# A change to a kernel

A Trainium2 kernel in raw Bass. Each change is traced through the code before it is run; then its result is given, and at the end why.

## The inputs

From the reference program:

~~~python
D_MODEL = 2048
BATCH = 1
SEQ = 256
DEPTH = 2
HEAD_DIM = 128
MIX_WIDTH = 2048
Q_BLOCK = 128
ROPE_THETA = 10000.0
EPS = 1e-6
MASKED = -1e30
FORCED = 1e9
NSA_HEADS = 8
NSA_KV_GROUPS = 2
NSA_CMP_LEN = 32
NSA_CMP_STRIDE = 16
NSA_CMP_HIDDEN = 256
NSA_SEL_LEN = 64
NSA_SEL_TOPN = 16
NSA_WINDOW = 512
DIFF_HEADS = 4
DIFF_QK_DIM = 64
DIFF_V_DIM = 128
DSA_HEADS = 12
DSA_KV_HEADS = 4
IDX_HEADS = 16
IDX_DIM = 64
DSA_TOPK_MAX = 256
MEM_HEADS = 4
MEM_LEN = 256
EVEN_SPLITS = (
    NSA_HEADS * HEAD_DIM,
    6 * NSA_KV_GROUPS * HEAD_DIM,
    NSA_HEADS * 3,
    NSA_HEADS * HEAD_DIM,
    DIFF_HEADS * 2 * DIFF_QK_DIM,
    DIFF_HEADS * 2 * DIFF_QK_DIM,
    DIFF_HEADS * DIFF_V_DIM,
    DIFF_HEADS * DIFF_V_DIM,
    MEM_HEADS * HEAD_DIM,
    MEM_HEADS * HEAD_DIM,
)
EVEN_IN = sum(EVEN_SPLITS)
ODD_IN = sum(ODD_SPLITS)
N_MIXERS = 2
N_ATTN_LAYERS = (DEPTH + N_MIXERS - 1) // N_MIXERS
N_RNN_LAYERS = DEPTH // N_MIXERS
GRID_W = 64
N_KV_HEADS = 4
CONV_W = 4
def setup_inputs(seed=0):
    out = dict(first_inputs(seed))
    for name, value in second_inputs(seed + 1).items():
        if name != "x":
            out[name + "_2"] = value
    return out
def setup_inputs(seed=0):
    import zlib
    import numpy as np
    out = dict(_drawn_inputs(seed))
    spreads = {}
    factors = {'mem_norm_gain': 8.0,
     'mem_qk_gain': 8.0,
     'nsa_qk_gain': 8.0,
     'diff_qk_gain': 4.472,
     'diff_lambda': 5.586,
     'diff_subln_gain': 4.977,
     'dsa_qk_gain': 8.0,
     'norm_mix_2': 3.554,
     'norm_ffn_2': 2.804,
     'attn_q_gain_2': 8.0,
     'attn_k_gain_2': 8.0,
     'rnn_b_a_2': 49.386,
     'rnn_b_i_2': 36.29,
     'rnn_conv_b_2': 3.407}
    for name, (base, spread) in spreads.items():
        noise = np.random.default_rng([zlib.crc32(name.encode()), seed]).standard_normal(out[name].shape)
        drawn = base * np.exp(spread * noise) if base else spread * noise
        out[name] = __import__('jax').numpy.asarray(drawn.astype(out[name].dtype))
    for name, factor in factors.items():
        out[name] = (out[name] * factor).astype(out[name].dtype)
    return out
~~~

## The kernel

This version passes the check below. Parts that the changes do not touch are left out, as marked.

~~~python
import math
from contextlib import ExitStack
import numpy as np
import concourse.bass as bass
import concourse.mybir as mybir
F32 = mybir.dt.float32
F32R = mybir.dt.float32r
BF16 = mybir.dt.bfloat16
ACT = mybir.ActivationFunctionType
ALU = mybir.AluOpType
AX = mybir.AxisListType.X
P = 128
T = 256
MT = T // P
D = 2048
# ... lines 16 to 18 left out
DH = 128
NSA_H, NSA_G = 8, 2
NSA_R = NSA_H // NSA_G
DIFF_H, DIFF_D = 4, 64
MEM_H = 4
DSA_H, DSA_G = 12, 4
# ... lines 25 to 27 left out
CMP_LEN, CMP_STRIDE, CMP_HID = 32, 16, 256
NCMP = (T - CMP_LEN) // CMP_STRIDE + 1
D_FF = 5632
FT = D_FF // P
CHUNK = 512
RAW = 4
GRAN = 2048
HALF = GRAN // 2
HL = 4
RNN_BLOCKS, RNN_W = 8, 256
# ... lines 38 to 43 left out
GROW = dict(mem=0, nsa=512, diff=1024, subln=1152, dsa=1280, aq=1536, ak=1664, lam=1792)
GROWS = 2048
GC_NORM, GC_MEM, GC_MIX, GC_FFN, GC_N = 0, 32, 48, 80, 112
RC_CONVW, RC_CONVB, RC_BA, RC_BI, RC_LAM, RC_N = 0, 64, 80, 112, 144, 176
CT = {}
# ... lines 49 to 52 left out
    CT[_name] = _at
    _at += _n
CT_N = _at
# ... lines 56 to 81 left out
class Signal:
    def __init__(self, ctx, nc, name, step=1):
        self.sem = ctx.enter_context(nc.semaphore(name))
        self.base = 0
        self.step = step
    def at(self, n):
        return (self.base + n) * self.step
    def advance(self, n):
        self.base += n
    def mark(self):
        return Mark(self.sem, self.base, self.step)
class Mark:
    def __init__(self, sem, base, step):
        self.sem, self.base, self.step = sem, base, step
    def at(self, n):
        return (self.base + n) * self.step
class Chain:
    def __init__(self, ctx, nc, name):
        self.sem = ctx.enter_context(nc.semaphore(name))
        self.count = 0
# ... lines 102 to 107 left out
def build(nc, i, out):
    ctx = ExitStack()
    with ctx:
# ... lines 111 to 115 left out
        def take(name, shape, dt=F32, offset=None):
            size = int(np.prod(shape[1:])) * mybir.dt.size(dt) if hasattr(mybir.dt, "size") else int(np.prod(shape[1:])) * (2 if dt == BF16 else 4)
            off = place[0] if offset is None else offset
            t = nc.alloc_sbuf_tensor_at(name, shape, dt, offset=off)
            if offset is None:
                place[0] += (size + 31) // 32 * 32
            return t, off
        e.X, _ = take("resid", [P, MT, D])
        e.AH, a_off = take("act_hi", [P, KT, T], F32R)
        e.AL, _ = take("act_lo", [P, KT, T], F32R)
        e.RAW = [take(f"weights{s}", [P, GRAN])[0] for s in range(RAW)]
# ... lines 127 to 131 left out
        e.PR, p_off = take("proj", [P, MT, EVEN_IN])
        e.KV, _ = take("mem_kv", [P, 2, MT, 1024])
        kv_off = _
        e.CT, _ = take("shape_consts", [P, CT_N])
        e.G, _ = take("gain_rows", [P, GROWS])
        e.GC, _ = take("gain_cols", [P, GC_N])
        e.RC, _ = take("rnn_cols", [P, RC_N])
        e.PET, _ = take("cmp_pos_cols", [P, 64])
        e.W2, _ = take("cmp_w2", [P, 2, 2, DH])
        e.STAT, _ = take("stats", [P, 512])
        e.HSQ, e_off = take("head_squares", [P, MT * CHUNK])
        e.KCT, _ = take("cmp_k_t", [P, 64])
        e.VC, _ = take("cmp_v", [64, DH])
        e.CB, _ = take("causal_bf16", [P, P], BF16)
        e.IB, _ = take("ident_bf16", [P, P], BF16)
        e.NB, nb_off = take("topk_bias_bf16", [P, MT, T], BF16)
        e.LAM, _ = take("lambda", [P, 8])
# ... lines 149 to 156 stand in the diff
        e.QT, _ = take("heads_t", [P, 32, T], F32, a_off)
        e.HT, _ = take("ffn_hidden_t", [P, FT, T], F32, p_off)
        e.GATE, _ = take("ffn_gate", [P, MT, CHUNK], F32, p_off + FT * T * 4)
        e.HID, _ = take("ffn_hidden", [P, MT, CHUNK], F32, p_off + FT * T * 4 + MT * CHUNK * 4)
        e.HH, _ = take("ffn_hidden_hi", [P, 4, T], F32R, a_off)
        e.HLO, _ = take("ffn_hidden_lo", [P, 4, T], F32R, a_off + 4096)
        e.XY, _ = take("rnn_xy", [P, MT, 2 * D], F32, p_off)
        e.XBT, _ = take("rnn_xb_t", [P, KT, T], F32, p_off + 32768)
        e.XC, _ = take("rnn_conv", [P, KT, T], F32, a_off)
        e.HF, _ = take("rnn_forward", [P, KT, T], F32, a_off + 16384)
        e.RA, _ = take("rnn_decay", [P, KT, T], F32, p_off)
        e.RTH = [take(f"rnn_gate{h}", [P, KT, T], F32, off)[0] for h, off in enumerate((w_off, p_off + 16384))]
        e.RIX = [take(f"rnn_input{h}", [P, KT, T], F32, off)[0] for h, off in enumerate((w_off + 16384, p_off + 32768))]
        e.RSQ, _ = take("rnn_decay_squared", [P, 2, 2, T], F32, p_off + 49152)
        e.YBT, _ = take("rnn_gelu_t", [P, KT, T], F32, kv_off)
        e.PS = ctx.enter_context(nc.psum_tensor("psum", [P, 8, 512], F32))
        e.JUNK, _ = take("squares", [P, 1, D], BF16, e_off)
# ... lines 174 to 176 left out
        e.s_used = Signal(ctx, nc, "s_used")
# ... lines 178 to 186 left out
        e.s_turned = Signal(ctx, nc, "s_turned")
        e.s_ahi = Signal(ctx, nc, "s_ahi")
# ... lines 189 to 204 left out
        e.s_setup = Signal(ctx, nc, "s_setup")
# ... lines 206 to 216 left out
        e.s_radicand = Signal(ctx, nc, "s_radicand")
        e.s_rooted = Signal(ctx, nc, "s_rooted")
# ... lines 219 to 235 stand in the diff
        flow = Flow(e)
        flow.add(Gemm, evac="resid", prep=gated)
        flow.add(Gemm, evac="proj", prep=Norm(e, e.X[:], GC_NORM + KT, lead=CHUNK_LEAD), post=odd_heads(e))
        flow.emit()
        gated = odd_mixer(e)
        flow = Flow(e)
        flow.add(Gemm, evac="resid", prep=gated)
        flow.add(Gemm, evac="proj", prep=Norm(e, e.X[:], GC_MIX, lead=CHUNK_LEAD), post=gqa_heads(e))
        flow.emit()
        turned = gqa_mixer(e)
        flow = Flow(e)
        flow.add(Gemm, evac="resid", prep=turned)
        flow.add(FfnUp, prep=Norm(e, e.X[:], GC_FFN, lead=CHUNK_LEAD))
        flow.add(FfnDown)
        flow.add(Gemm, evac="xy", prep=Norm(e, e.X[:], GC_MIX + KT, lead=HALF_LEAD))
        flow.emit()
        rnn_mixer(e)
        flow = Flow(e)
        flow.add(Gemm, evac="resid")
        flow.add(FfnUp, prep=Norm(e, e.X[:], GC_FFN + KT, lead=CHUNK_LEAD))
# ... lines 256 to 266 stand in the diff
    gate, up, down = [], [], []
    for layer in range(2):
        gate.append(dense(i["ffn_w_gate_2"][layer], D_FF))
        up.append(dense(i["ffn_w_up_2"][layer], D_FF))
# ... lines 271 to 277 stand in the diff
    queue += [dense(i["w_out"][0], D), dense(i["odd_w_in"][0], ODD_IN), dense(i["w_out"][1], D)]
    queue += [dense(i["attn_w_qkv_2"][0], 3072), dense(i["attn_w_o_2"][0], D)]
# ... lines 280 to 283 left out
def load(e, sp, g, dst, src, k=None):
    slot = k
    free = (g - RAW + 1) * 2
    if not isinstance(g, int) or free > 0:
        sp.wait_ge(e.s_lo.sem, free)
    sp.dma_start(dst, src).then_inc(e.s_load[slot].sem, 16)
def rnn_granule(e, g8, wa, wi):
    return [w[d, g8].rearrange("(i p) j -> p i j", p=P) for w in (wa, wi) for d in range(2)]
def prefetch(e, sp):
    if not e.queue:
        return
    gm, g0 = e.queue[0], e.gran
    for q in range(4):
        if "rnn" in gm:
            sp.wait_ge(e.s_lo.sem, (g0 + q - RAW + 1) * 2)
            for part, src in enumerate(rnn_granule(e, q, *gm["rnn"])):
# ... lines 300 to 308 stand in the diff
    for s in (e.s_hi, e.s_used, e.s_lo):
        s.advance(2 * n)
# ... lines 311 to 315 left out
class Flow:
    def __init__(self, e):
        self.e, self.stages = e, []
    def add(self, kind, **args):
        prev = self.stages[-1] if self.stages else None
        stage = kind(self.e, prev, **args)
        if prev is not None:
            prev.next = stage
        self.stages.append(stage)
# ... lines 325 to 328 left out
            def _(sp):
                for stage in self.stages:
                    stage.sync(sp)
                prefetch(e, sp)
            @block.scalar
            def _(act):
                for stage in self.stages:
                    stage.scalar(act)
            @block.vector
            def _(dve):
                for stage in self.stages:
                    stage.vector(dve)
            @block.gpsimd
            def _(pool):
                for stage in self.stages:
                    stage.pool(pool)
            @block.tensor
            def _(pe):
                for stage in self.stages:
                    stage.tensor(pe)
class Stage:
    def __init__(self, e, prev, granules, prep=None):
        self.e, self.prev, self.next, self.prep = e, prev, None, prep
        self.g0, self.granules = e.gran, granules
        self.hi, self.lo, self.used = e.s_hi.mark(), e.s_lo.mark(), e.s_used.mark()
        self.load = [s.mark() for s in e.s_load]
        if prep is not None:
            prep.follow(prev)
        end_granules(e, granules)
    def fetched(self, j):
        return self.prev is None and isinstance(j, int) and j < 4
    def split_hi(self, act, j, slot, rounds, n=GRAN):
        e = self.e
        act.wait_ge(self.load[slot].sem, self.load[slot].at(rounds))
        for b in range(2):
            free = self.used.at(j * 2 + b - HL + 1)
            if not isinstance(j, int) or free > 0:
                act.wait_ge(self.used.sem, free)
            e.nc.scalar.activation(e.WH[(2 * slot + b) % HL][:, 0:n // 2], e.RAW[slot][:, b * n // 2:(b + 1) * n // 2],
                                   ACT.Copy).then_inc(self.hi.sem, 1)
    def split_lo(self, dve, j, slot, n=GRAN):
        e = self.e
        for b in range(2):
            s = (2 * slot + b) % HL
# ... lines 373 to 378 stand in the diff
        pass
# ... lines 380 to 393 stand in the diff
        if prep is not None:
            prep.end()
        if post is not None:
            post.end()
    def banks(self, c):
        at = 2 * ((self.first_bank + c) % 2)
        return slice(at, at + 2)
    def ready(self):
        return [(self.evac.sem, self.evac.at(q + 1)) for q in range(4)]
    def sync(self, sp):
# ... lines 404 to 409 stand in the diff
        e, w = self.e, self.widths[c]
        eng.wait_ge(self.used.sem, self.used.at(c * 8 + 8))
        src = e.PS[:, self.banks(c), 0:w]
        if self.kind in ("proj", "xy", "kv"):
# ... lines 414 to 428 stand in the diff
        if self.kind != "resid":
            self.evacuate(act, self.last)
# ... lines 431 to 433 left out
    def scalar(self, act):
        mine = self.kind != "resid"
        prep, post = self.prep, self.post
        for c, w in enumerate(self.widths):
            for q in range(4):
# ... lines 439 to 446 left out
                    prep.after_hi(act, q)
                if c > 0 and post is not None:
# ... lines 449 to 454 stand in the diff
                for q in range(4):
                    post.scalar(act, self.last, q)
    def vector(self, dve):
        mine = self.kind == "resid"
        prep, post = self.prep, self.post
        for c, w in enumerate(self.widths):
            for q in range(4):
# ... lines 462 to 469 left out
                    prep.after_lo(dve, q)
                if post is not None:
# ... lines 472 to 477 stand in the diff
                for q in range(4):
# ... lines 479 to 485 stand in the diff
        e, prep = self.e, self.prep
        if prep is not None:
            prep.before_tensor(pe)
        for c, w in enumerate(self.widths):
            banks = self.banks(c)
# ... lines 491 to 497 stand in the diff
                    wh, wl = (x[(2 * q + b) % HL][:, 0:2 * w].rearrange("p (k n) -> p k n", n=w) for x in (e.WH, e.WL))
# ... lines 499 to 505 left out
                    last.then_inc(self.used.sem, 1)
                if c == 0 and prep is not None:
# ... lines 508 to 565 stand in the diff
                             (GROW["nsa"], DH, DH ** -0.5), (GROW["diff"], DIFF_D, DIFF_D ** -0.5),
                             (GROW["dsa"], DH, DH ** -0.5), (GROW["aq"], DH, DH ** -0.5),
                             (GROW["subln"], DH, 1.0 - LAMBDA_INIT)):
                ch(dve, nc.vector.tensor_scalar(e.G[:, at:at + n], e.G[:, at:at + n], float(f), None, ALU.mult))
# ... lines 570 to 583 stand in the diff
        self.final = prev.ready()
        self.out = e.s_out.mark()
        e.s_out.advance(4)
    def sync(self, sp):
        e = self.e
        dst = e.out[0].rearrange("(m p) d -> p m d", p=P)
        for q in range(4):
            cols = slice(q * CHUNK, (q + 1) * CHUNK)
            sp.wait_ge(*self.final[q])
            sp.dma_start(dst[:, :, cols], e.X[:, :, cols]).then_inc(self.out.sem, 16)
        sp.wait_ge(self.out.sem, self.out.at(4))
    def scalar(self, act):
        self.prev.carry_scalar(act)
    def vector(self, dve):
        self.prev.carry_vector(dve)
# ... lines 599 to 609 stand in the diff
    def __init__(self, e, tile, lead=None):
        self.e, self.tile, self.lead = e, tile, lead
        self.banks = tuple(range(8)) if lead is None else lead.banks
        self.turned, self.ahi, self.alo = e.s_turned.mark(), e.s_ahi.mark(), e.s_alo.mark()
        self.final = None
# ... lines 615 to 619 left out
    def turn(self, pe, q):
# ... lines 621 to 632 left out
    def before_tensor(self, pe):
# ... lines 634 to 647 stand in the diff
            self.turn_hi(act, self.lead.late_halves[q])
    def early_hi(self, act, q):
# ... lines 650 to 656 stand in the diff
            self.turn_lo(dve, self.lead.late_halves[q])
# ... lines 658 to 660 left out
    def pool(self, pool):
        pass
    def turn_hi(self, act, q):
        e = self.e
        for b in (2 * q, 2 * q + 1):
            act.wait_ge(self.turned.sem, self.turned.at(b + 1))
            src = e.PS[:, self.banks[b], :]
# ... lines 668 to 674 left out
    def turn_lo(self, dve, q):
        e = self.e
        for b in (2 * q, 2 * q + 1):
            dve.wait_ge(self.ahi.sem, self.ahi.at(b + 1))
            src = e.PS[:, self.banks[b], :]
# ... lines 680 to 691 left out
class Norm(Turn):
# ... lines 693 to 699 stand in the diff
    def ready(self, pe, k):
        if k % 4 == 0:
            pe.wait_ge(*self.final[k // 4])
    def after_hi(self, act, q):
# ... lines 704 to 710 stand in the diff
                act.wait_ge(self.square.sem, self.square.at(m))
            e.nc.scalar.activation(e.JUNK[:, 0, :], self.src[:, m, :], ACT.Square, accum_out=self.ss[:, m:m + 1]).then_inc(self.square.sem, 1)
# ... lines 713 to 715 left out
    def after_lo(self, dve, q):
        super().after_lo(dve, q)
        e = self.e
        if q == 3:
            dve.wait_ge(self.square.sem, self.square.at(MT))
            e.nc.vector.tensor_scalar(self.ms, self.ss, 1.0 / D, EPS, ALU.mult, ALU.add).then_inc(self.mean.sem, 1)
# ... lines 722 to 727 left out
class Gated(Turn):
    def __init__(self, e, parts):
        tiles = [val + t * P for val, gate, w in parts for t in range(w // P)]
        super().__init__(e, lambda k, m: e.PR[:, m, tiles[k]:tiles[k] + P])
        self.gate, self.pooled = e.s_gate.mark(), e.s_pool.mark()
        self.pieces = [(val + t, gate + t) for val, gate, w in parts for t in range(0, w, CHUNK)]
# ... lines 734 to 739 left out
    def apply(self, eng, piece, signal):
# ... lines 741 to 743 left out
        eng.tensor_tensor(y, y, e.PR[:, :, gate:gate + CHUNK], ALU.mult).then_inc(signal.sem, 1)
    def pool(self, pool):
        self.apply(self.e.nc.gpsimd, len(self.pieces) - 1, self.pooled)
# ... lines 747 to 751 left out
    def end(self):
        super().end()
# ... lines 754 to 773 stand in the diff
            for job in jobs:
# ... lines 775 to 780 left out
    def runs(self, c0, w):
        out, at = [], c0
# ... lines 783 to 796 left out
        at = 64 + (job["index"] % 8 * 3 + kind) * 16
        return self.e.STAT[:, at:at + n]
    def scalar(self, act, c, q):
        e = self.e
        jobs = self.of(c)
        if q == 1 and jobs:
            act.wait_ge(self.evac.sem, self.evac.at(c + 1))
# ... lines 804 to 811 left out
        if q == 3:
            for job in jobs:
                act.wait_ge(self.hmean.sem, self.hmean.at(job["index"] + 1))
                e.nc.scalar.activation(self.stat(job, 1), self.stat(job, 0), ACT.Sqrt).then_inc(self.hroot.sem, 1)
    def vector(self, dve, c, q):
        e = self.e
        ch = e.v_chain
        if q == 0:
            for job in self.of(c - 1):
                h, w = job["v"].shape[2:]
                gain = e.G[:, job["gain"]:job["gain"] + w].unsqueeze(1).unsqueeze(1).to_broadcast([P, MT, h, w])
                e.nc.vector.tensor_tensor(job["v"], job["v"], gain, ALU.mult).then_inc(self.hnorm.sem, 1)
        for job in self.of(c):
# ... lines 825 to 830 left out
            if q == 3:
                dve.wait_ge(self.hroot.sem, self.hroot.at(job["index"] + 1))
# ... lines 833 to 835 left out
    def pool(self, pool):
        e = self.e
        ch = e.p_chain
        mult = lambda out, a, b: e.nc.gpsimd.tensor_tensor(out, a, b, ALU.mult)
        for jobs in self.chunks:
            for job in jobs:
                if job["rot"] is None:
                    continue
                if job["gain"] is None:
                    pool.wait_ge(self.evac.sem, self.evac.at(job["chunk"] + 1))
                else:
                    pool.wait_ge(self.hnorm.sem, self.hnorm.at(job["index"] + 1))
# ... lines 848 to 865 left out
def even_heads(e):
    c = EVEN
    return Heads(e, [(c["q"], NSA_H, DH, GROW["nsa"], ROPE),
                     (c["ks"], NSA_G, DH, GROW["nsa"] + 2 * DH, ROPE),
                     (c["kw"], NSA_G, DH, GROW["nsa"] + 3 * DH, ROPE),
# ... lines 871 to 877 stand in the diff
    c = ODD
    return Heads(e, [(c["iq"], IDX_H, IDX_D, None, ROPE64),
                     (c["ik"], 1, IDX_D, None, ROPE64),
# ... lines 881 to 887 stand in the diff
                 None, 0, [], (GQA_H + 2 * GQA_G) * DH)
# ... lines 889 to 896 left out
        def _(act):
            nc.scalar.activation(sq.rearrange("p (m h d) -> p m h d", m=MT, h=h), v, ACT.Square).then_inc(e.s_square.sem, 1)
            act.wait_ge(e.s_mean.sem, e.s_mean.at(1))
            nc.scalar.activation(root, mean, ACT.Sqrt).then_inc(e.s_root.sem, 1)
# ... lines 901 to 915 left out
def turn_tiles(e, tiles, dst, beside=None):
    nc = e.nc
    shared = 2 if beside is None else 1
    groups = [tiles[j:j + 4] for j in range(0, len(tiles), 4)]
    with nc.Block() as block:
        @block.tensor
        def _(pe):
            for b, group in enumerate(groups):
                if b >= 8:
                    s = (e.s_ahi, e.s_alo)[b % shared]
                    pe.wait_ge(s.sem, s.at((b - 8) // shared + 1))
                for j, t in enumerate(group):
                    last = nc.tensor.transpose(e.PS[:, b % 8, j * P:(j + 1) * P], t, e.CT[:, 0:P])
                last.then_inc(e.s_turned.sem, 1)
        @block.scalar
        def _(act):
            for b in range(0, len(groups), shared):
                act.wait_ge(e.s_turned.sem, e.s_turned.at(b + 1))
                n = len(groups[b]) * P
                nc.scalar.activation(dst[:, b * 512:b * 512 + n], e.PS[:, b % 8, 0:n], ACT.Copy).then_inc(e.s_ahi.sem, 1)
        @block.vector
        def _(dve):
            if beside is not None:
                beside(dve)
            for b in range(1, len(groups) if beside is None else 0, 2):
                dve.wait_ge(e.s_turned.sem, e.s_turned.at(b + 1))
                n = len(groups[b]) * P
                nc.vector.tensor_copy(dst[:, b * 512:b * 512 + n], e.PS[:, b % 8, 0:n]).then_inc(e.s_alo.sem, 1)
# ... lines 944 to 947 left out
def attention(e, steps):
    nc = e.nc
    n = len(steps)
    TURN, VALUES = 2, 4
    BUF = 3
    EBUF = 4
    S = lambda j: e.PS[:, j % BUF, 0:T]
# ... lines 955 to 958 left out
    col = lambda kind, j: e.STAT[:, kind * 64 + j:kind * 64 + j + 1]
# ... lines 960 to 1029 left out
                        dve.wait_ge(e.s_stored.sem, e.s_stored.at(j - s["add"] + 1))
                        ins = nc.vector.scalar_tensor_tensor(s["dst"], O(j), r, s["dst"], ALU.mult, ALU.add)
                    else:
                        ins = nc.vector.tensor_scalar(s["dst"], O(j), r, None, ALU.mult)
# ... lines 1034 to 1042 left out
def causal_steps(e, q, k, v, dst, add, factor, bias=None):
# ... lines 1044 to 1047 left out
        out.append(dict(q=q[:, m * P:(m + 1) * P], k=k[:, 0:nk * P], v=[v[:, t, :] for t in range(nk)], mask=mask,
                        dst=dst[:, m, :], add=MT if add else 0, factor=factor(m)))
# ... lines 1050 to 1053 left out
def heads(view, at, n, w=DH):
    return view[:, :, at:at + n * w].rearrange("p m (h d) -> p m h d", h=n)
# ... lines 1056 to 1058 left out
    kv = e.KV[:, 0]
    compress(e)
    cols = [c["q"] + h * DH for h in range(NSA_H)] + [c["bq"] + h * DH for h in range(DIFF_H)] + \
# ... lines 1062 to 1069 left out
        dst = pr[:, :, c["q"] + h * DH:c["q"] + (h + 1) * DH]
# ... lines 1071 to 1075 left out
        dst = pr[:, :, c["bq"] + h * DH:c["bq"] + (h + 1) * DH]
        for comp in range(2):
            rows = slice(comp * DIFF_D, (comp + 1) * DIFF_D)
            steps += causal_steps(e, e.QT[rows, at_bq + h, :], e.QT[rows, at_bk + h, :], pr[:, :, c["bv"] + h * DH:c["bv"] + (h + 1) * DH],
                                  dst, comp == 1, lambda m, comp=comp: e.LAM[:, 5:6] if comp else None)
# ... lines 1081 to 1089 left out
    gm = e.queue.pop(0)
# ... lines 1091 to 1094 left out
    kc, sq, t = e.SCR[0:64, 2304:2432], e.SCR[0:64, 2432:2560], e.SCR[0:64, 2560:2816]
# ... lines 1096 to 1099 left out
        def _(sp):
            g0 = e.gran
            for q in range(4):
                load(e, sp, g0 + 4 + q, e.RAW[q][:].rearrange("p (k n) -> p k n", n=CMP_HID), gm["second"](0, q), q)
            e.gran += 8
            prefetch(e, sp)
            e.gran -= 8
# ... lines 1107 to 1186 left out
def compressed_attention(e):
    nc = e.nc
    c = EVEN
    S = lambda m: e.PS[:, m, 0:256].rearrange("p (r g c) -> p r g c", r=NSA_R, g=NSA_G)
    EC = lambda m: e.SCR[:, m * 256:(m + 1) * 256]
    used = lambda m: EC(m).rearrange("p (r g c) -> p r g c", r=NSA_R, g=NSA_G)[:, :, :, 0:NCMP]
# ... lines 1193 to 1220 left out
        def _(act):
            for m in range(MT):
                act.wait_ge(e.s_negmax.sem, e.s_negmax.at(m + 1))
                nc.scalar.activation(used(m), used(m), ACT.Exp).then_inc(e.s_exp.sem, 1)
            for m in range(MT):
                act.wait_ge(e.s_pturned.sem, e.s_pturned.at(m + 1))
                nc.scalar.activation(ECT(m), e.PS[0:64, 2 + m, :], ACT.Copy).then_inc(e.s_pcopied.sem, 1)
# ... lines 1228 to 1258 left out
    kv = e.KV[:, 1]
    acc = index_scores(e)
    cols = [c["q"] + h * DH for h in range(DSA_H)] + [c["mq"] + h * DH for h in range(MEM_H)] + [c["k"] + g * DH for g in range(DSA_G)]
# ... lines 1262 to 1281 left out
        def _(dve):
            for a in range(2):
                nc.vector.tensor_copy(twice[:, :, a, :], pr[:, :, c["ik"]:c["ik"] + IDX_D])
            w = pr[:, :, c["iw"]:c["iw"] + IDX_H]
            nc.vector.tensor_scalar(w, w, IDX_H ** -0.5 * IDX_D ** -0.5, None, ALU.mult)
    turn_tiles(e, [pr[:, m, c["iq"] + j * P:c["iq"] + (j + 1) * P] for j in range(8) for m in range(MT)] +
               [twice[:, m].rearrange("p a d -> p (a d)") for m in range(MT)], e.QT[:].rearrange("p a t -> p (a t)"))
# ... lines 1289 to 1497 left out
    def __init__(self, e, prev):
        self.src = e.queue.pop(0)["down"]
        self.n = FT // 4
        super().__init__(e, prev, FT)
        self.evac = e.s_evac.mark()
        e.s_evac.advance(2)
        e.parity = 0
# ... lines 1505 to 1568 left out
    def add(self, dve, h):
        e = self.e
        dve.wait_ge(self.used.sem, self.used.at(2 * FT - 2 + 2 * h))
        for m in range(MT):
            x = e.X[:, m, h * 2 * CHUNK:(h + 1) * 2 * CHUNK]
            b = self.BANK[m][h]
            ins = e.nc.vector.tensor_tensor(x, x, e.PS[:, b:b + 2, :].rearrange("p b n -> p (b n)"), ALU.add)
        ins.then_inc(self.evac.sem, 1)
# ... lines 1577 to 1722 left out
        def _(pool):
            for g, (n, d) in enumerate(groups):
                pool.wait_ge(e.s_sigmoid.sem, e.s_sigmoid.at(2 * g + 2))
                nc.gpsimd.tensor_tensor(mine(e.RIX, g), mine(e.RIX, g), of(e.XC, n), ALU.mult).then_inc(e.s_input.sem, 1)
# ... lines 1727 to 1820 left out
~~~

## The check

Each version is built for the chip and then run in the instruction-level simulator with its race detector on. The run must end, and the outputs must be finite and agree with the reference within bounds. A version can fail by a data race, a semaphore race, a deadlock, NaN or inf, wrong values, a read of memory that it has not written, or a refusal by the build. The simulator fills memory that was never written with NaN and refuses most reads of bytes that still belong to an earlier tile.

## Change 1, to the kernel above

~~~diff
--- before.py
+++ after.py
@@ -149,8 +149,9 @@
         e.RS, _ = take("rstd", [P, MT])
         e.CMB, _ = take("cmp_bias", [P, MT, NCMP])
         e.RP, _ = take("rnn_rates", [P, 6, 32])
-        e.ROT, _ = take("rotation_temps", [P, 2, CHUNK // 2])
+        e.ROT, rot_off = take("rotation_temps", [P, 2, CHUNK // 2])
         assert place[0] <= 229368, place[0]
+        e.ROWS, _ = take("const_rows", [P, 3, P], F32, rot_off)
         e.SCR, _ = take("scratch", [P, 4 * GRAN], F32, w_off)
         e.PROBS, _ = take("probs", [P, 4, T], F32, w_off)
         e.PROBST, _ = take("probs_t", [P, 4, T], F32, w_off + 4 * T * 4)
@@ -219,17 +220,22 @@
         e.s_scanned = Signal(ctx, nc, "s_scanned")
         e.s_summed = Signal(ctx, nc, "s_summed")
         e.s_const = Signal(ctx, nc, "s_const", 16)
-        e.s_mem = Signal(ctx, nc, "s_mem", 16)
-        e.s_x = Signal(ctx, nc, "s_x", 16)
+        e.s_ident = Signal(ctx, nc, "s_ident", 16)
+        e.s_cols = Signal(ctx, nc, "s_cols", 16)
+        e.s_gains = Signal(ctx, nc, "s_gains", 16)
+        e.s_gturned = Signal(ctx, nc, "s_gturned")
+        e.s_gcopied = Signal(ctx, nc, "s_gcopied")
+        e.s_mem = [Signal(ctx, nc, f"s_mem{q}", 16) for q in range(4)]
+        e.s_x = [Signal(ctx, nc, f"s_x{q}", 16) for q in range(4)]
         e.s_rows = Signal(ctx, nc, "s_rows", 16)
         e.s_out = Signal(ctx, nc, "s_out", 16)
         e.v_chain, e.a_chain, e.p_chain = (Chain(ctx, nc, f"s_{n}_chain") for n in ("vector", "scalar", "pool"))
         e.gran = 0
         e.parity = 0
         e.queue = plan(e)
-        load_constants(e)
         flow = Flow(e)
-        flow.add(Gemm, evac="kv", prep=Norm(e, e.PR[:, :, 0:D], GC_MEM, loaded=e.s_mem))
+        flow.add(First)
+        flow.add(Gemm, evac="kv", prep=Norm(e, e.PR[:, :, 0:D], GC_MEM, loaded=e.s_mem, lead=STREAM), beside=Constants(e))
         flow.add(Gemm, evac="proj", prep=Norm(e, e.X[:], GC_NORM, loaded=e.s_x, lead=CHUNK_LEAD), post=even_heads(e))
         flow.emit()
         gated = even_mixer(e)
@@ -256,11 +262,14 @@
         flow.add(FfnDown)
         flow.add(Store)
         flow.emit()
+def even_width(cols):
+    return 2 * -(-cols // (2 * -(-cols // CHUNK)))
 def plan(e):
     i = e.i
     def dense(w, cols):
         v = w.rearrange("(q k p) n -> p q k n", p=P, k=4)
-        return dict(cols=cols, view=lambda c, q, n=CHUNK: v[:, q, :, bass.ds(c * CHUNK, n)])
+        width = even_width(cols)
+        return dict(cols=cols, width=width, view=lambda c, q, n=width: v[:, q, :, bass.ds(c * width, n)])
     def compress(w):
         v = w.rearrange("(q k p) n -> p q k n", p=P, k=8)
         return dict(cols=CMP_HID, view=lambda c, q, n=CMP_HID: v[:, q, :, :])
@@ -271,7 +280,7 @@
         down.append(i["ffn_w_down_2"][layer].rearrange("(k p) n -> p k n", p=P))
     wa, wi = i["rnn_w_a_2"][0], i["rnn_w_i_2"][0]
     kv = i["mem_w_kv"].rearrange("l (q k p) n -> l p q k n", p=P, k=4)
-    queue = [dict(cols=2048, view=lambda c, q, n=CHUNK: kv[c // 2, :, q, :, c % 2 * CHUNK:c % 2 * CHUNK + n])]
+    queue = [dict(cols=2048, width=CHUNK, view=lambda c, q, n=CHUNK: kv[c // 2, :, q, :, c % 2 * CHUNK:c % 2 * CHUNK + n])]
     queue += [dense(i["even_w_in"][0], EVEN_IN)]
     cmp_keys, cmp_values = (compress(i["nsa_cmp_w1"][0, j]) for j in range(2))
     queue += [dict(cmp_keys, second=cmp_values["view"])]
@@ -300,9 +309,9 @@
                 sp.dma_start(e.RAW[q][:, part * 512:(part + 1) * 512].rearrange("p (i j) -> p i j", i=2),
                              src).then_inc(e.s_load[q].sem, 16)
         else:
-            w = min(CHUNK, gm["cols"])
-            src = gm["view"](0, q, w)
-            load(e, sp, g0 + q, e.RAW[q][:].rearrange("p (k n) -> p k n", n=w), src, q)
+            w = min(gm.get("width", CHUNK), gm["cols"])
+            k = GRAN // CMP_HID if w == CMP_HID else 4
+            load(e, sp, g0 + q, e.RAW[q][:, 0:k * w].rearrange("p (k n) -> p k n", n=w), gm["view"](0, q, w), q)
 def arrived(e, eng, slot, rounds):
     eng.wait_ge(e.s_load[slot].sem, e.s_load[slot].at(rounds))
 def end_granules(e, n):
@@ -373,6 +382,9 @@
             dve.wait_ge(self.hi.sem, self.hi.at(j * 2 + b + 1))
             e.nc.vector.tensor_tensor(e.WL[s][:, 0:n // 2], e.RAW[slot][:, b * n // 2:(b + 1) * n // 2],
                                       e.WH[s][:, 0:n // 2].bitcast(F32), ALU.subtract).then_inc(self.lo.sem, 1)
+    banked = True
+    def before_load(self, sp, j):
+        pass
     def pool(self, pool):
         pass
     def carry_scalar(self, act):
@@ -380,14 +392,17 @@
     def carry_vector(self, dve):
         pass
 class Gemm(Stage):
-    def __init__(self, e, prev, evac, prep=None, post=None):
+    def __init__(self, e, prev, evac, prep=None, post=None, beside=None):
         gm = e.queue.pop(0)
+        self.beside = beside
         self.view = gm["view"]
-        self.widths = [min(CHUNK, gm["cols"] - c) for c in range(0, gm["cols"], CHUNK)]
+        self.width = gm["width"]
+        self.widths = [min(self.width, gm["cols"] - c) for c in range(0, gm["cols"], self.width)]
         n = len(self.widths)
         super().__init__(e, prev, 4 * n, prep)
         self.kind, self.post, self.last = evac, post, n - 1
-        self.first_bank = e.parity if prev is not None else 0
+        self.behind = prev is not None and prev.banked
+        self.first_bank = e.parity if self.behind else 0
         e.parity = (self.first_bank + n) % 2
         self.evac = e.s_evac.mark()
         e.s_evac.advance(n)
@@ -404,6 +419,8 @@
         e = self.e
         for c, w in enumerate(self.widths):
             for q in range(4):
+                if self.prev is not None:
+                    self.prev.before_load(sp, 4 * c + q)
                 if not self.fetched(4 * c + q):
                     load(e, sp, self.g0 + 4 * c + q, e.RAW[q][:, 0:4 * w].rearrange("p (k n) -> p k n", n=w), self.view(c, q, w), q)
     def evacuate(self, eng, c):
@@ -414,15 +431,15 @@
             if self.kind == "kv":
                 dst = e.KV[:, c // 2][:, :, c % 2 * CHUNK:c % 2 * CHUNK + w]
             else:
-                dst = dict(proj=e.PR, xy=e.XY)[self.kind][:, :, c * CHUNK:c * CHUNK + w]
+                dst = dict(proj=e.PR, xy=e.XY)[self.kind][:, :, c * self.width:c * self.width + w]
             if self.prep is not None and c == 0:
                 eng.wait_ge(self.prep.scaled.sem, self.prep.scaled.at(1))
-            runs = [(0, w, ACT.Copy)] if self.post is None else self.post.runs(c * CHUNK, w)
+            runs = [(0, w, ACT.Copy)] if self.post is None else self.post.runs(c * self.width, w)
             for lo, hi, func in runs:
                 for m in range(MT):
                     ins = e.nc.scalar.activation(dst[:, m, lo:hi], src[:, m, lo:hi], func, scale=e.RS[:, m:m + 1])
         else:
-            x = e.X[:, :, c * CHUNK:c * CHUNK + w]
+            x = e.X[:, :, c * self.width:c * self.width + w]
             ins = e.nc.vector.tensor_tensor(x, x, src, ALU.add)
         ins.then_inc(self.evac.sem, 1)
     def carry_scalar(self, act):
@@ -449,6 +466,8 @@
                     post.scalar(act, c - 1, q)
                 if c == self.last and self.next is not None:
                     self.next.prep.early_hi(act, q)
+                if self.beside is not None:
+                    self.beside.scalar(act, 4 * c + q)
         if self.next is None:
             self.carry_scalar(act)
             if post is not None:
@@ -472,6 +491,8 @@
                     post.vector(dve, c - 1, q)
                 if c == self.last and self.next is not None:
                     self.next.prep.early_lo(dve, q)
+                if self.beside is not None:
+                    self.beside.vector(dve, 4 * c + q)
         if self.next is None:
             self.carry_vector(dve)
             if post is not None:
@@ -479,7 +500,7 @@
                     post.vector(dve, self.last, q)
                 post.vector(dve, self.last + 1, 0)
     def pool(self, pool):
-        for part in (self.prep, self.post):
+        for part in (self.prep, self.beside, self.post):
             if part is not None:
                 part.pool(pool)
     def tensor(self, pe):
@@ -491,7 +512,7 @@
             for q in range(4):
                 if prep is not None and c == 0:
                     pe.wait_ge(prep.alo.sem, prep.alo.at(2 * q + 2))
-                if q == 0 and (c >= 2 or self.prev is not None):
+                if q == 0 and (c >= 2 or self.behind):
                     pe.wait_ge(self.evac.sem, self.evac.at(c - 1))
                 for b in range(2):
                     pe.wait_ge(self.lo.sem, self.lo.at(c * 8 + q * 2 + b + 1))
@@ -508,58 +529,89 @@
                     prep.after_tensor(pe, q)
                 if c == self.last and self.next is not None:
                     self.next.prep.early_tensor(pe, q)
-def load_constants(e):
-    nc, i = e.nc, e.i
-    rows = e.SCR[:, 0:384].rearrange("p (t n) -> p t n", t=3)
-    flat = lambda a: a.rearrange("(a n) -> a n", a=1) if len(a.shape) == 1 else a.rearrange("(a j) n -> a (j n)", a=1)
-    row_loads = [(GROW["mem"], flat(i["mem_qk_gain"].rearrange("l j n -> (l j) n"))), (GROW["nsa"], flat(i["nsa_qk_gain"][0])),
-                 (GROW["diff"], flat(i["diff_qk_gain"][0])), (GROW["dsa"], flat(i["dsa_qk_gain"][0])), (GROW["subln"], flat(i["diff_subln_gain"][0])),
-                 (GROW["aq"], flat(i["attn_q_gain_2"][0])), (GROW["ak"], flat(i["attn_k_gain_2"][0])), (GROW["lam"], flat(i["diff_lambda"][0]))]
-    with nc.Block() as block:
-        @block.sync
-        def _(sp):
-            sp.dma_start(e.CT[:], i["consts"]).then_inc(e.s_const.sem, 16)
-            sp.dma_start(e.PR[:, :, 0:D], i["mem"][0].rearrange("(m p) d -> p m d", p=P)).then_inc(e.s_mem.sem, 16)
-            for at, name, n in ((GC_NORM, "norm_gain", 32), (GC_MEM, "mem_norm_gain", 16),
-                                (GC_MIX, "norm_mix_2", 32), (GC_FFN, "norm_ffn_2", 32)):
-                src = i[name]
-                src = src.rearrange("(k p) -> k p", p=P) if len(src.shape) == 1 else src.rearrange("l (k p) -> (l k) p", p=P)
-                sp.dma_start(rows[at:at + n, 0, :], src).then_inc(e.s_const.sem, 16)
-            prefetch(e, sp)
-            sp.dma_start(e.X[:], i["x"][0].rearrange("(m p) d -> p m d", p=P)).then_inc(e.s_x.sem, 16)
-        @block.scalar
-        def _(act):
-            for at, name, n in ((RC_CONVW, "rnn_conv_w_2", 64), (RC_CONVB, "rnn_conv_b_2", 16), (RC_BA, "rnn_b_a_2", 32)):
-                src = i[name]
-                src = src.rearrange("a (k p) -> (a k) p", p=P) if len(src.shape) == 2 else src.rearrange("a l (k p) -> (a l k) p", p=P)
-                act.dma_start(rows[at:at + n, 1, :], src).then_inc(e.s_const.sem, 16)
-            for at, name in ((0, "rnn_b_i_2"), (32, "rnn_lambda_2")):
-                act.dma_start(rows[at:at + 32, 2, :], i[name].rearrange("a l (k p) -> (a l k) p", p=P)).then_inc(e.s_const.sem, 16)
-            act.dma_start(rows[64:128, 2, :], i["nsa_cmp_pos"][0].rearrange("j l d -> (j l) d")).then_inc(e.s_const.sem, 16)
-            act.dma_start(e.W2[:], i["nsa_cmp_w2"][0].rearrange("j (i p) d -> p j i d", p=P)).then_inc(e.s_const.sem, 16)
-            act.wait_ge(e.s_turned.sem, e.s_turned.at(1))
-            nc.scalar.activation(e.GC[:], e.PS[:, 0, 0:GC_N], ACT.Copy).then_inc(e.s_ahi.sem, 1)
-            nc.scalar.activation(e.RC[:, 0:112], e.PS[:, 1, 0:112], ACT.Copy).then_inc(e.s_ahi.sem, 1)
-            nc.scalar.activation(e.RC[:, 112:176], e.PS[:, 2, 0:64], ACT.Copy).then_inc(e.s_ahi.sem, 1)
-            nc.scalar.activation(e.PET[:], e.PS[:, 2, 64:128], ACT.Copy).then_inc(e.s_ahi.sem, 1)
+                if self.beside is not None:
+                    self.beside.tensor(pe, 4 * c + q)
+class First(Stage):
+    banked = False
+    def __init__(self, e, prev):
+        super().__init__(e, prev, 0)
+    def sync(self, sp):
+        pass
+    def before_load(self, sp, j):
+        e, i = self.e, self.e.i
+        if j < 4:
+            sp.dma_start(e.PR[:, :, j * CHUNK:(j + 1) * CHUNK],
+                         i["mem"][0].rearrange("(m p) d -> p m d", p=P)[:, :, j * CHUNK:(j + 1) * CHUNK]).then_inc(e.s_mem[j].sem, 16)
+        if j == 5:
+            sp.dma_start(e.CT[:, P:CT_N], i["consts"][:, P:CT_N]).then_inc(e.s_const.sem, 16)
+        if j in (6, 8, 10, 12):
+            q = (j - 6) // 2
+            sp.dma_start(e.X[:, :, q * CHUNK:(q + 1) * CHUNK],
+                         i["x"][0].rearrange("(m p) d -> p m d", p=P)[:, :, q * CHUNK:(q + 1) * CHUNK]).then_inc(e.s_x[q].sem, 16)
+    def scalar(self, act):
+        e, i, nc = self.e, self.e.i, self.e.nc
+        act.dma_start(e.CT[:, 0:P], i["consts"][:, 0:P]).then_inc(e.s_ident.sem, 16)
+        for at, name, n in ((GC_MEM, "mem_norm_gain", 16), (GC_NORM, "norm_gain", 32), (GC_MIX, "norm_mix_2", 32), (GC_FFN, "norm_ffn_2", 32)):
+            src = i[name]
+            src = src.rearrange("(k p) -> k p", p=P) if len(src.shape) == 1 else src.rearrange("l (k p) -> (l k) p", p=P)
+            act.dma_start(e.ROWS[at:at + n, 0, :], src).then_inc(e.s_gains.sem, 16)
+        act.wait_ge(e.s_gturned.sem, e.s_gturned.at(1))
+        nc.scalar.activation(e.GC[:], e.PS[:, 3, 0:GC_N], ACT.Copy).then_inc(e.s_gcopied.sem, 1)
+        act.wait_ge(e.s_gcopied.sem, e.s_gcopied.at(1))
+    def vector(self, dve):
+        dve.wait_ge(self.e.s_gcopied.sem, self.e.s_gcopied.at(1))
+    def tensor(self, pe):
+        e = self.e
+        pe.wait_ge(e.s_ident.sem, e.s_ident.at(1))
+        pe.wait_ge(e.s_gains.sem, e.s_gains.at(4))
+        e.nc.tensor.transpose(e.PS[:, 3, 0:GC_N], e.ROWS[0:GC_N, 0, :], e.CT[0:GC_N, 0:GC_N]).then_inc(e.s_gturned.sem, 1)
+class Constants:
+    TURN, COPY, LAMBDA = 6, 8, 10
+    def __init__(self, e):
+        i = e.i
+        self.e = e
+        flat = lambda a: a.rearrange("(a n) -> a n", a=1) if len(a.shape) == 1 else a.rearrange("(a j) n -> a (j n)", a=1)
+        self.row_loads = [(GROW["mem"], flat(i["mem_qk_gain"].rearrange("l j n -> (l j) n"))), (GROW["nsa"], flat(i["nsa_qk_gain"][0])),
+                          (GROW["diff"], flat(i["diff_qk_gain"][0])), (GROW["dsa"], flat(i["dsa_qk_gain"][0])),
+                          (GROW["subln"], flat(i["diff_subln_gain"][0])), (GROW["aq"], flat(i["attn_q_gain_2"][0])),
+                          (GROW["ak"], flat(i["attn_k_gain_2"][0])), (GROW["lam"], flat(i["diff_lambda"][0]))]
+        self.used = e.s_used.mark()
+        self.col_loads = [(RC_CONVW, 1, "rnn_conv_w_2", 64), (RC_CONVB, 1, "rnn_conv_b_2", 16), (RC_BA, 1, "rnn_b_a_2", 32),
+                          (0, 2, "rnn_b_i_2", 32), (32, 2, "rnn_lambda_2", 32)]
+    def pool(self, pool):
+        e, i = self.e, self.e.i
+        pool.wait_ge(self.used.sem, self.used.at(4))
+        for at, t, name, n in self.col_loads:
+            src = i[name]
+            src = src.rearrange("a (k p) -> (a k) p", p=P) if len(src.shape) == 2 else src.rearrange("a l (k p) -> (a l k) p", p=P)
+            pool.dma_start(e.ROWS[at:at + n, t, :], src).then_inc(e.s_cols.sem, 16)
+        pool.dma_start(e.ROWS[64:128, 2, :], i["nsa_cmp_pos"][0].rearrange("j l d -> (j l) d")).then_inc(e.s_cols.sem, 16)
+        pool.dma_start(e.W2[:], i["nsa_cmp_w2"][0].rearrange("j (i p) d -> p j i d", p=P)).then_inc(e.s_cols.sem, 16)
+        for at, src in self.row_loads:
+            pool.dma_start(e.G[:, at:at + src.shape[1]], src.to_broadcast([P, src.shape[1]])).then_inc(e.s_rows.sem, 16)
+        pool.wait_ge(e.s_cols.sem, e.s_cols.at(7))
+    def tensor(self, pe, s):
+        e, nc = self.e, self.e.nc
+        if s == self.TURN:
+            pe.wait_ge(e.s_cols.sem, e.s_cols.at(7))
+            nc.tensor.transpose(e.PS[:, 4, 0:112], e.ROWS[0:112, 1, :], e.CT[0:112, 0:112])
+            nc.tensor.transpose(e.PS[:, 5, 0:128], e.ROWS[:, 2, :], e.CT[:, 0:P]).then_inc(e.s_gturned.sem, 1)
+    def scalar(self, act, s):
+        e, nc = self.e, self.e.nc
+        if s == self.COPY:
+            act.wait_ge(e.s_gturned.sem, e.s_gturned.at(2))
+            nc.scalar.activation(e.RC[:, 0:112], e.PS[:, 4, 0:112], ACT.Copy)
+            nc.scalar.activation(e.RC[:, 112:176], e.PS[:, 5, 0:64], ACT.Copy)
+            nc.scalar.activation(e.PET[:], e.PS[:, 5, 64:128], ACT.Copy).then_inc(e.s_gcopied.sem, 1)
+        if s == self.LAMBDA:
             act.wait_ge(e.s_setup.sem, e.s_setup.at(1))
             nc.scalar.activation(e.LAM[:, 2:4], e.LAM[:, 0:2], ACT.Exp).then_inc(e.s_setup.sem, 1)
-        @block.gpsimd
-        def _(pool):
-            for at, src in row_loads:
-                pool.dma_start(e.G[:, at:at + src.shape[1]], src.to_broadcast([P, src.shape[1]])).then_inc(e.s_rows.sem, 16)
-        n_const, n_rows = 5 + 7, len(row_loads)
-        @block.tensor
-        def _(pe):
-            pe.wait_ge(e.s_const.sem, e.s_const.at(n_const))
-            nc.tensor.transpose(e.PS[:, 0, 0:GC_N], rows[0:GC_N, 0, :], e.CT[0:GC_N, 0:GC_N])
-            nc.tensor.transpose(e.PS[:, 1, 0:112], rows[0:112, 1, :], e.CT[0:112, 0:112])
-            nc.tensor.transpose(e.PS[:, 2, 0:128], rows[:, 2, :], e.CT[:, 0:P]).then_inc(e.s_turned.sem, 1)
-        @block.vector
-        def _(dve):
-            ch = e.v_chain
-            dve.wait_ge(e.s_const.sem, e.s_const.at(n_const))
-            dve.wait_ge(e.s_rows.sem, e.s_rows.at(n_rows))
+    def vector(self, dve, s):
+        e, nc, ch = self.e, self.e.nc, self.e.v_chain
+        if s == self.COPY:
+            dve.wait_ge(e.s_gcopied.sem, e.s_gcopied.at(2))
+            dve.wait_ge(e.s_const.sem, e.s_const.at(1))
+            dve.wait_ge(e.s_rows.sem, e.s_rows.at(len(self.row_loads)))
             ch(dve, nc.vector.tensor_copy(e.CB[:], e.CT[:, CT["causal"]:CT["causal"] + P]))
             ch(dve, nc.vector.tensor_copy(e.IB[:], e.CT[:, 0:P]))
             for at, n, f in ((GROW["mem"], DH, DH ** -0.5), (GROW["mem"] + 2 * DH, DH, DH ** -0.5),
@@ -570,14 +622,10 @@
             lam = e.G[:, GROW["lam"]:GROW["lam"] + 256].rearrange("p (a b d) -> p a b d", a=2, b=2)
             ch(dve, nc.vector.tensor_tensor(e.STAT[:, 0:128].rearrange("p (a d) -> p a d", a=2), lam[:, :, 0, :], lam[:, :, 1, :], ALU.mult))
             nc.vector.tensor_reduce(e.LAM[:, 0:2], e.STAT[:, 0:128].rearrange("p (a d) -> p a d", a=2), AX, ALU.add).then_inc(e.s_setup.sem, 1)
+        if s == self.LAMBDA:
             dve.wait_ge(e.s_setup.sem, e.s_setup.at(2))
             ch(dve, nc.vector.tensor_tensor(e.LAM[:, 4:5], e.LAM[:, 3:4], e.LAM[:, 2:3], ALU.subtract))
             nc.vector.tensor_scalar(e.LAM[:, 5:6], e.LAM[:, 4:5], -LAMBDA_INIT, None, ALU.add)
-    e.s_const.advance(n_const)
-    e.s_rows.advance(n_rows)
-    e.s_turned.advance(1)
-    e.s_ahi.advance(4)
-    e.s_setup.advance(2)
 class Store(Stage):
     def __init__(self, e, prev):
         super().__init__(e, prev, 0)
@@ -599,11 +647,12 @@
     def tensor(self, pe):
         pass
 class Lead:
-    def __init__(self, banks, early_tensor, early_halves, late_tensor, late_halves):
-        self.banks = banks
+    def __init__(self, banks, early_tensor, early_halves, late_tensor, late_halves, at_once=False):
+        self.banks, self.at_once = banks, at_once
         self.early_tensor, self.early_halves = early_tensor, early_halves
         self.late_tensor, self.late_halves = late_tensor, late_halves
 CHUNK_LEAD = Lead((4, 5, 6, 7, 4, 5, 6, 7), {0: 0, 1: 1, 2: 2}, {2: 0, 3: 1}, {1: 3}, {0: 2, 3: 3})
+STREAM = Lead((4, 5, 6, 7, 4, 5, 6, 7), {}, {}, {0: 1, 1: 2, 2: 3}, {}, at_once=True)
 HALF_LEAD = Lead((6, 7, 6, 7, 4, 5, 6, 7), {}, {}, {0: 2, 1: 3}, {0: 0, 1: 1, 2: 2, 3: 3})
 class Turn:
     gain = None
@@ -634,14 +683,16 @@
         if self.lead is None:
             for q in range(4):
                 self.turn(pe, q)
+        elif self.lead.at_once:
+            self.turn(pe, 0)
     def after_tensor(self, pe, q):
         if self.lead is not None and q in self.lead.late_tensor:
             self.turn(pe, self.lead.late_tensor[q])
     def early_tensor(self, pe, q):
-        if q in self.lead.early_tensor:
+        if not self.lead.at_once and q in self.lead.early_tensor:
             self.turn(pe, self.lead.early_tensor[q])
     def before_hi(self, act, q):
-        if self.lead is None:
+        if self.lead is None or self.lead.at_once:
             self.turn_hi(act, q)
     def after_hi(self, act, q):
         if self.lead is not None and q in self.lead.late_halves:
@@ -650,7 +701,7 @@
         if q in self.lead.early_halves:
             self.turn_hi(act, self.lead.early_halves[q])
     def before_lo(self, dve, q):
-        if self.lead is None:
+        if self.lead is None or self.lead.at_once:
             self.turn_lo(dve, q)
     def after_lo(self, dve, q):
         if self.lead is not None and q in self.lead.late_halves:
@@ -693,7 +744,7 @@
     def __init__(self, e, src, gain, loaded=None, lead=None):
         super().__init__(e, lambda k, m: src[:, m, k * P:(k + 1) * P], lead)
         if loaded is not None:
-            self.final = [(loaded.sem, loaded.at(1))] * 4
+            self.final = [(part.sem, part.at(1)) for part in loaded]
         self.src, self.gain = src, gain
         self.square, self.mean, self.root, self.scaled = (s.mark() for s in (e.s_square, e.s_mean, e.s_root, e.s_scaled))
         self.ss, self.ms, self.rt = (e.STAT[:, 2 * j:2 * j + 2] for j in range(3))
@@ -704,7 +755,8 @@
         super().after_hi(act, q)
         e = self.e
         if q == 2:
-            act.wait_ge(*self.final[3])
+            for part in self.final:
+                act.wait_ge(*part)
         if q >= 2:
             m = q - 2
             if m:
@@ -754,20 +806,22 @@
         self.e.s_gate.advance(len(self.pieces) - 1)
         self.e.s_pool.advance(1)
 class Heads:
-    def __init__(self, e, groups, extra, extra_chunk, funcs, cols):
+    def __init__(self, e, groups, extra, extra_at, funcs, cols):
         self.e, self.funcs = e, funcs
         self.evac, self.square, self.hsquare, self.hmean, self.hroot, self.hnorm = (
             s.mark() for s in (e.s_evac, e.s_square, e.s_hsquare, e.s_hmean, e.s_hroot, e.s_hnorm))
-        n = (cols + CHUNK - 1) // CHUNK
-        self.chunks = [[] for _ in range(n)]
+        width = even_width(cols)
+        self.chunks = [[] for _ in range(-(-cols // width))]
         for col, count, w, gain, rot in groups:
             view = heads(e.PR, col, count, w)
-            ends = [(col + (h + 1) * w - 1) // CHUNK for h in range(count)]
+            ends = [(col + (h + 1) * w - 1) // width for h in range(count)]
             for c in sorted(set(ends)):
                 a, b = ends.index(c), ends.index(c) + ends.count(c)
                 self.chunks[c].append(dict(v=view[:, :, a:b, :], gain=gain, rot=rot, chunk=c))
         if extra is not None:
-            self.chunks[extra_chunk].append(dict(v=extra[0], gain=extra[1], rot=None, chunk=extra_chunk))
+            free = extra_at // width
+            assert not any(job["gain"] is not None for job in self.chunks[free])
+            self.chunks[free].append(dict(v=extra[0], gain=extra[1], rot=None, chunk=free))
         self.norms = 0
         for jobs in self.chunks:
             at = 0
@@ -871,7 +925,7 @@
                      (c["bq"], 2 * DIFF_H, DIFF_D, GROW["diff"], ROPE64),
                      (c["bk"], 2 * DIFF_H, DIFF_D, GROW["diff"] + DIFF_D, ROPE64),
                      (c["mq"], MEM_H, DH, GROW["mem"], None)],
-                 (heads(e.KV[:, 0], 0, MEM_H), GROW["mem"] + DH), c["kc"] // CHUNK,
+                 (heads(e.KV[:, 0], 0, MEM_H), GROW["mem"] + DH), c["bv"] + 256,
                  [(c["g"], c["g"] + 3 * NSA_H, ACT.Sigmoid)] +
                  [(c[z], c[z] + w, ACT.Silu) for z, w in (("z", NSA_H * DH), ("bz", DIFF_H * DH), ("mz", MEM_H * DH))], EVEN_IN)
 def odd_heads(e):
@@ -881,7 +935,7 @@
                      (c["q"], DSA_H, DH, GROW["dsa"], ROPE),
                      (c["k"], DSA_G, DH, GROW["dsa"] + DH, ROPE),
                      (c["mq"], MEM_H, DH, GROW["mem"] + 2 * DH, None)],
-                 (heads(e.KV[:, 1], 0, MEM_H), GROW["mem"] + 3 * DH), c["v"] // CHUNK,
+                 (heads(e.KV[:, 1], 0, MEM_H), GROW["mem"] + 3 * DH), c["iq"],
                  [(c[z], c[z] + w, ACT.Silu) for z, w in (("z", DSA_H * DH), ("mz", MEM_H * DH))], ODD_IN)
 def gqa_heads(e):
     return Heads(e, [(0, GQA_H, DH, GROW["aq"], ROPE_AXIAL), (GQA_H * DH, GQA_G, DH, GROW["ak"], ROPE_AXIAL)],
~~~

### Trace

1. The hunks, in order.
- `e.ROWS` [128,3,128] F32 aliases `rotation_temps` at `rot_off`.
- New signals are `s_ident`, `s_cols`, `s_gains`, `s_gturned`, `s_gcopied` and four each of `s_mem` and `s_x`. `load_constants` gives way to stage `First` and the helper `Constants`.
- `even_width` sets the column width in `dense`; the kv entry gets 512 and `prefetch` reads it.
- Stage gains `banked` and `before_load`. Gemm gains `beside`, `width` and `behind`.
- `First` loads mem, consts and x in pieces and turns gains in PSUM bank 3. `Constants` uses banks 4 and 5.
- The `advance` calls of the removed block go. `STREAM` and `at_once` change the turn order.
- Norm waits on four load parts. Heads uses the even width and moves the extra job.

2. Alias size. `ROT` holds 2·256·4 = 2048 bytes per partition and `ROWS` holds 3·128·4 = 1536, so it fits inside with no growth. Could pool rotation overwrite `ROWS` before the PE reads it? `Heads.pool` waits on `evac` or `hnorm` of the proj Gemm. Its evacuations wait on `used` from proj matmuls, which the PE issues after the kv transposes. The Trainium skill's PSUM page has matmuls completing in program order. Closed.

3. Who writes `ROWS`? Plane 0 gets rows 0-31, 32-47, 48-79 and 80-111, which is the 112 read. Plane 1 gets 0-63, 64-79 and 80-111, again 112. Plane 2 gets 0-31, 32-63 and 64-127, all 128 rows. The PE waits for `s_gains.at(4)` = 64 and `s_cols.at(7)` = 112. The issued DMAs number four, and five plus two. These are full counts, so no partial completion can satisfy them.

4. `First` and bank 3. The PE waits for ident and gains, writes bank 3, and raises `s_gturned` to 1. ACT copies to `GC`, raises `s_gcopied` to 1 and waits on it; DVE waits for the same. The kv Gemm has `behind` false, so c=0 uses banks 0-1 and c=1 uses 2-3 without an evac wait. Does c=1 collide with the copy? The PE first waits for `lo`, which needs `hi`, which ACT issues only after its wait on `s_gcopied`. Ordered.

5. Weights and mem loads. `fetched` is false since `prev` is `First`, so granules 0-3 are loaded in `sync`. `free` at g=3 is (3-4+1)·2 = 0, so no wait. `before_load(j)` puts mem piece j ahead of granule j. The new `before_load` is defined on Stage, so other predecessors have it. At j=5 the rest of CT is issued, at 6, 8, 10 and 12 the x pieces. Each piece has its own semaphore.

6. `STREAM` turns. `turn(0)` is before the matmuls, into banks 4,5. After q=0 comes `turn(1)` into 6,7, after q=1 `turn(2)` into 4,5, after q=2 `turn(3)` into 6,7. Before q=1's matmuls the PE waits `alo` 4, and before q=0's `alo` 2, so bank reuse finds both readers done (`turn_lo` waits for `ahi`). `before_hi` for q=1 needs `turn(1)`, which needs q=0's granule; ACT and DVE have finished that by then. No cycle. The squares read all columns and now wait for all four parts.

7. `Constants` in PSUM. At s=6 (c=1, q=2) the PE writes banks 4 and 5. Their last readers were covered by `alo` 6 at c=0, q=2. ACT copies at s=8. The next writer is proj's `early_tensor` at s=12. The PE has by then waited `lo` up to 26, hence `hi` 26 for granule 12, which ACT issued after the s=8 copies; ACT is strict FIFO. Ordered.

8. Deadlock around s=8. ACT's `split_hi(8)` needs `used` 13 and 14, which is granule 6. The matmuls of s=6 precede the transposes there, and the latter wait for pool DMAs issued after `used` 4. DVE at s=8 has already given `lo` 18, then waits for `gcopied` 2, const and rows. Const was issued at j=5. At s=10 ACT needs `used` 17 and 18, from `lo` 18, then `s_setup` 1 from DVE's reduce. DVE at s=10 waits for 2. Every wait has an earlier supplier.

9. `STAT[:,0:128]` at s=8 overlaps Norm's columns 0-5. Norm's values must be consumed by then. The lines joining `root` to `scaled` are left out; the first evacuation waits on `scaled`, whose value is derived from them. The next Norm's ACT squares come after ACT's wait on `s_setup` 1, raised by the reduce that reads the products. That closes the reuse.

10. Other consumers. Pool reads rope columns of CT only after `hnorm`, from DVE, which waited `s_const`. DVE reads the identity after `gcopied`, downstream of ident. `W2` is in the seven column loads. All of `G` is waited for by `s_rows.at(8)` before it is scaled.

11. Widths. EVEN_IN is 6680: 14 chunks, width 2·ceil(6680/28) = 478, last 466. Matmul width is under 512 and `4*w` = 1912 fits `RAW`. D, D_FF and 3072 give 512. The compress prefetch gives w=256, k=8, all 2048 elements as before. ODD_SPLITS is not printed, but the formula never exceeds 512. Whether left-out queue entries reaching Gemm are built by `dense` is not visible.

12. Heads straddling a boundary. The end column decides the job's chunk. Chunk 0 gets q heads ending at 127, 255, 383; chunk 1 gets 511 to 895, four heads = 512 columns, exactly filling `HSQ` at MT=2. With splits in input order, chunk 8 (3824-4301) gets five `bq` and two `bk` heads, 448 columns, and chunk 12 gets four `mq` heads, 512. The extra goes to (4632+256)//478 = 10, which has only `bv` and `bz`. For the odd layer `iq` jobs have gain None; a normed head sharing the chunk depends on the unprinted order.

13. Removed advances. `s_turned` and `s_ahi` are no longer raised by constants, so base 0 is right. `s_const` and `s_rows` have no other printed user. `s_setup` ends at 2 with base 0; a later user would pass early, but no printed line is one. No fault can be asserted there.

14. Weighing. No fault follows from the printed lines. The riskiest new access is the transposing into banks 4 and 5 during the kv Gemm; `prep.alo.at(2 * q + 2)` closes it in front, the `lo` wait before the next turn behind. Remaining risk sits in left-out users of `s_setup`, queue entries and the odd layout. The forecast is a pass.

Verdict before the run: it passes the check (chance of passing: 77 in 100).

### Result

The version passed the check. It also gave the right result on a Trainium2 chip.

## Why change 1 passed

A near version failed with a data race:

~~~text
RaceCondition: Single-core race (core 0)
READ(gain_cols_68) without proper synchronization with prior op WRITE(gain_cols_68) which is Activation instruction #6, but this READ is only synchronized with Activation instructions through #0.
Prior Instruction I-274 : ACT Activation wait:S[s_gturned]>=1 out=[dt.float32@gain_cols_68_set:[[112, 128], [1, 112]]] in=[dt.float32@psum_set+1536:[[4096, 128], [1, 112]], 0, 1, 0] func=ActivationFunctionType.Copy  update:S[s_gcopied]++1
[cut]
~~~

From that version to this one (the hunks that bear on the fault; 3 others are left out):

~~~diff
--- before.py
+++ after.py
@@ -557,4 +558,5 @@
         act.wait_ge(e.s_gturned.sem, e.s_gturned.at(1))
         nc.scalar.activation(e.GC[:], e.PS[:, 3, 0:GC_N], ACT.Copy).then_inc(e.s_gcopied.sem, 1)
+        act.wait_ge(e.s_gcopied.sem, e.s_gcopied.at(1))
     def vector(self, dve):
         dve.wait_ge(self.e.s_gcopied.sem, self.e.s_gcopied.at(1))
~~~

The easiest place to break was `e.GC`, written by ACT from PSUM bank 3 in `First.scalar` and read soon after by ACT itself and by DVE in the kv Gemm's turns. DVE is held by `dve.wait_ge(self.e.s_gcopied.sem, self.e.s_gcopied.at(1))`. ACT is held by its own `act.wait_ge(e.s_gcopied.sem, e.s_gcopied.at(1))`, directly behind the copy.

The near version lacks that ACT wait. Its message names the write, I-274, the Activation copy of bank 3 (`psum_set+1536`) into `gain_cols_68` with `s_gcopied` raised, and a READ of the same tensor synchronized with Activation instructions only through #0, while the write is #6. The reader's line is cut from the message; an ACT gain read in `turn_hi` is likely, because the DVE wait is in both versions. The rule comes from the message: queue order on ACT does not order a read after a write there. The Trainium skill's VectorE page measures the same kind of hazard on the chip, a ScalarE accumulator output used as the next op's `scale` operand being read stale.

The three other differing hunks are left out, so what they change cannot be read here, and no run isolates them.

The trace in hindsight. The forecast was right. Step 4 came nearest: it quotes ACT's wait on `s_gcopied`, but uses it for bank 3 against c=1 and never asks whether ACT's and DVE's reads of `GC` are ordered after the copy. Step 14 named banks 4 and 5 as the riskiest access, and the near version broke on `GC` instead.

Step 12, "chunk 8 (3824-4301) gets five `bq` and two `bk` heads, 448 columns", recounts correctly: `bq` is 3608-4119, with ends from 3863 on, and `bk` starts at 4120.

Step 10 is too broad where it says that pool reads the rope columns of CT "only after `hnorm`": `Heads.pool` waits on `evac` for a job whose gain is None, as the odd layer's `iq` and `ik` jobs are. It does no harm here, because those jobs run in a later flow than the one in which DVE waits for `s_const`.

Steps 9, 11, 12 and 13 rested partly on left-out lines. The pass settles for this run the doubts over the odd layout, the queue entries and later `s_setup` users.

To carry over. When a setup block is folded into a running pipeline, check each small constant that is read in the same Block in which it is written: for a semaphore wait on every other engine that reads it there, and, where the engine whose compute wrote it reads it there too, for a wait or an explicit drain on that engine.
